# A change to a kernel

A Trainium2 kernel in Tile. Each change is traced through the code before it is run; then its result is given, and at the end why.

## The inputs

From the reference program:

~~~python
D_MODEL = 2048
BATCH = 1
SEQ = 512
DEPTH = 1
HEAD_DIM = 64
Q_BLOCK = 128
RMS_EPS = 1e-6
MASK_VALUE = -1e30
ALIBI_MAX_EXP = 8.0
FOX_HEADS = 7
NSA_HEADS = 8
NSA_KV_GROUPS = 2
NSA_CMP_LEN = 32
NSA_CMP_STRIDE = 16
NSA_SEL_BLOCK = 64
NSA_TOP_N = 16
NSA_WINDOW = 512
NSA_FORCE_SCORE = 1e4
DIL_CONFIGS = ((128, 1), (512, 4), (2048, 16))
DIL_HEADS_PER_GROUP = 3
DIL_HEADS = DIL_HEADS_PER_GROUP * len(DIL_CONFIGS)
DIFF_HEADS = 4
DIFF_QK_DIM = 64
DIFF_V_DIM = 2 * DIFF_QK_DIM
MIX_WIDTH = (FOX_HEADS + NSA_HEADS + DIL_HEADS) * HEAD_DIM + DIFF_HEADS * DIFF_V_DIM
D_FF = ((8 * D_MODEL + 3 * 256 - 1) // (3 * 256)) * 256
NSA_KV = NSA_KV_GROUPS * HEAD_DIM
N_IN = sum(w for _, w in IN_SPLITS)
kernel_name = 'hybrid_parallel_head_decoder'
_drawn_inputs = setup_inputs
def setup_inputs(seed: int = 0) -> dict:
    key = jax.random.key(seed)
    ks = jax.random.split(key, 18)
    D = D_MODEL
    def nrm(k, shape, scale):
        return jax.random.normal(k, shape, jnp.float32) * scale
    return {
        'x': nrm(ks[0], (BATCH, SEQ, D), 1.0),
        'c': nrm(ks[1], (BATCH, D), 1.0),
        'ada_w': nrm(ks[2], (DEPTH, D, 6 * D), 0.5 * D ** -0.5),
        'ada_b': nrm(ks[3], (DEPTH, 6 * D), 0.02),
        'norm_mix_g': 1.0 + nrm(ks[4], (DEPTH, D), 0.02),
        'norm_ffn_g': 1.0 + nrm(ks[5], (DEPTH, D), 0.02),
        'w_in': nrm(ks[6], (DEPTH, D, N_IN), D ** -0.5),
        'fox_f_bias': 3.0 + nrm(ks[7], (DEPTH, FOX_HEADS), 0.5),
        'nsa_cmp_w1': nrm(ks[8], (DEPTH, 2, NSA_CMP_LEN * HEAD_DIM, HEAD_DIM), (NSA_CMP_LEN * HEAD_DIM) ** -0.5),
        'nsa_cmp_w2': nrm(ks[9], (DEPTH, 2, HEAD_DIM, HEAD_DIM), 1.5 * HEAD_DIM ** -0.5),
        'nsa_cmp_pos': nrm(ks[10], (DEPTH, 2, NSA_CMP_LEN, HEAD_DIM), 0.1),
        'diff_lambda': nrm(ks[11], (DEPTH, 4, DIFF_QK_DIM), 0.1),
        'diff_subln_g': 1.0 + nrm(ks[12], (DEPTH, DIFF_V_DIM), 0.02),
        'w_out': nrm(ks[13], (DEPTH, MIX_WIDTH, D), MIX_WIDTH ** -0.5),
        'ffn_w_gate': nrm(ks[14], (DEPTH, D, D_FF), D ** -0.5),
        'ffn_w_up': nrm(ks[15], (DEPTH, D, D_FF), D ** -0.5),
        'ffn_w_down': nrm(ks[16], (DEPTH, D_FF, D), D_FF ** -0.5),
        'final_norm_g': 1.0 + nrm(ks[17], (D,), 0.02),
    }
def setup_inputs(seed=0):
    import zlib
    import numpy as np
    out = dict(_drawn_inputs(seed))
    spreads = {}
    factors = {'norm_mix_g': 8.0,
     'norm_ffn_g': 8.0,
     'fox_f_bias': 3.723,
     'nsa_cmp_pos': 8.0,
     'diff_lambda': 4.813,
     'diff_subln_g': 42.997,
     'final_norm_g': 8.208}
    for name, (base, spread) in spreads.items():
        noise = np.random.default_rng([zlib.crc32(name.encode()), seed]).standard_normal(out[name].shape)
        drawn = base * np.exp(spread * noise) if base else spread * noise
        out[name] = __import__('jax').numpy.asarray(drawn.astype(out[name].dtype))
    for name, factor in factors.items():
        out[name] = (out[name] * factor).astype(out[name].dtype)
    return out
~~~

## The kernel

This version passes the check below. Parts that the changes do not touch are left out, as marked.

~~~python
import math
from collections import deque
from contextlib import ExitStack
import numpy as np
import concourse.bass as bass
import concourse.tile as tile
from concourse import mybir
from concourse._compat import with_exitstack
from concourse.masks import make_identity
F32 = mybir.dt.float32
F32R = mybir.dt.float32r
AF = mybir.ActivationFunctionType
OP = mybir.AluOpType
AX = mybir.AxisListType
S, D, DFF, NIN = 512, 2048, 5632, 5919
KT = D // 128
TB = S // 128
HD = 64
EPS = 1e-6
DBG = None
NEG = -1e30
FOX_Q, FOX_K, FOX_V, FOX_F = 0, 448, 896, 1344
NSA_Q, CMP_K, GATE = 1351, 1863, 2631
DIL_Q, DIL_K, DIL_V = 2655, 3231, 3807
DIFF_Q, DIFF_K, DIFF_V = 4383, 4895, 5407
NSA_SLOPE = [float(np.float32(2.0 ** (-8.0 * h / 8))) for h in range(1, 9)]
DIL_SLOPE = [float(np.float32(2.0 ** (-8.0 * h / 9))) for h in range(1, 10)]
DIFF_SLOPE = [float(np.float32(2.0 ** (-8.0 * h / 4))) for h in range(1, 5)]
LAM_INIT = 0.8 - 0.6 * math.exp(-0.0)
class Stream:
    def __init__(self, nc, pool, raw_bufs, split_bufs):
        self.nc, self.pool = nc, pool
        self.items, self.loaded, self.his, self.los, self.pos = [], 0, 0, 0, 0
        self.rb, self.sb = raw_bufs, split_bufs
    def add(self, nk, ncol, parts, views=None, patch=None, use=None, keep=False):
        self.items.append(dict(nk=nk, ncol=ncol, parts=parts, views=views, patch=patch, use=use, keep=keep))
    def load(self, n):
        nc = self.nc
        while self.loaded < min(n, len(self.items)):
            it = self.items[self.loaded]
            raw = self.pool.tile([128, 512], F32, name="wraw", tag="wraw", bufs=self.rb)
            for r0, src in it.get("rows", ()):
                nc.sync.dma_start(raw[r0:r0 + 64], src)
            dst = raw[:, 0:it["nk"] * it["ncol"]].rearrange("p (k c) -> p k c", k=it["nk"])
            for c0, w, src in it["parts"]:
                nc.sync.dma_start(dst[:, :, c0:c0 + w], src)
            it["raw"] = raw
            self.loaded += 1
    def split_hi(self, n):
        nc = self.nc
        while self.his < min(n, len(self.items)):
# ... lines 52 to 55 left out
            else:
                it["hi"] = self.pool.tile([128, 512], F32R, name="whi", tag="whi", bufs=self.sb)
# ... lines 58 to 63 left out
    def split_lo(self, n):
        nc = self.nc
        self.split_hi(n)
        while self.los < min(n, len(self.items)):
            it = self.items[self.los]
            raw = it.pop("raw")
            if not it["use"]:
                it["lo"] = self.pool.tile([128, 512], F32R, name="wlo", tag="wlo", bufs=self.sb)
                w = it["nk"] * it["ncol"]
                for of, to in it["views"] or [(lambda t: t[:, 0:w],) * 2]:
                    nc.vector.tensor_tensor(to(it["lo"]), of(raw), to(it["hi"]).bitcast(F32), OP.subtract)
# ... lines 75 to 77 left out
            self.load(self.los + self.rb - it["keep"])
    def get(self):
        while True:
            it = self.items[self.pos]
            self.split_lo(self.pos + 1)
            self.pos += 1
            if not it["use"]:
                return it.pop("hi"), it.pop("lo"), it["nk"], it["ncol"]
    def ahead(self):
        n, p, q = 0, self.pos, self.pos
        while p < len(self.items) and n < self.sb - 2:
            if not self.items[p]["use"]:
                n, q = n + 1, p
            p += 1
        self.split_lo(q)
        self.split_hi(p)
class Pump:
    def __init__(self, width, held, base):
        self.width, self.held, self.base = width, held, base
        self.waiting, self.active, self.chain = deque(), [], deque(maxlen=6)
        self.now, self.credit, self.n, self.ended = 0.0, 0.0, 0, {0}
    def add(self, prep, steps, after=0, chained=False, wait=0.0):
        self.n += 1
        self.waiting.append(dict(prep=prep, steps=steps, n=self.n, after=after, chained=chained, wait=wait, done=0,
                                 due=0.0))
        return self.n
    def prepare(self, n):
        for u in list(self.waiting)[0:n]:
            if u["prep"]:
                u["prep"]()
                u["prep"], u["due"] = None, self.now + u["wait"]
    def may(self, u, due):
        if due and u["due"] > self.now:
            return False
        if u["chained"]:
            c = list(self.chain)
            if u in c:
                c = c[0:c.index(u)]
            if c and c[-1]["done"] <= u["done"]:
                return False
            for start, end, n in self.held:
                if u["done"] == start and sum(1 for v in c if start < v["done"] <= end) >= n:
                    return False
        return True
    def step(self, due=False):
        self.prepare(3)
        for u in self.active:
            if self.may(u, due):
                break
        else:
            for u in self.waiting:
                if u["chained"] or u["after"] in self.ended:
                    break
            else:
                u = None
            if not u or len(self.active) >= self.width or u["after"] not in self.ended or not self.may(u, due):
                return bool(self.active) and not due and self.force()
            self.waiting.remove(u)
            self.active.append(u)
            if u["chained"]:
                self.chain.append(u)
        self.go(u)
        return True
    def force(self):
        raise RuntimeError("attention's steps wait for each other")
    def go(self, u):
        try:
            cost, wait = next(u["steps"])
        except StopIteration as e:
            cost, wait = e.value
            self.active.remove(u)
            self.ended.add(u["n"])
        u["done"] += 1
        if u["n"] in self.ended:
            u["done"] = 99
        self.now += cost
        u["due"] = self.now + wait
        self.credit -= cost + self.base
    def run(self, us, ratio):
        self.now += us
        self.credit = min(self.credit + us * ratio, 1.5)
        while self.credit > 0 and self.step(True):
            pass
    def until(self, n):
        while n not in self.ended and self.step():
            pass
    def drain(self):
        while self.step():
            pass
BASE = 0.5
FOX_DIL = [("f0", "f1"), ("f2", "f3"), ("f4", "f5"), ("f6", "d2"), ("d0", "d1"), ("d3", "d4"), ("d6", "d7"), ("d5", "d8")]
def _cols(which, head):
    base = {"qf": FOX_Q, "kf": FOX_K, "vf": FOX_V, "qd": DIL_Q, "kd": DIL_K, "vd": DIL_V}[which + head[0]]
    return (HD, base + HD * int(head[1]))
PROJ = [([("k", 0), ("k", 1), ("k", 2)], [(384, FOX_K)]), ([("v", 0), ("v", 1), ("v", 2)], [(384, FOX_V)])]
PROJ += [([("q", p), ("k", p), ("v", p)], [_cols(w, h) for w in "qkv" for h in FOX_DIL[p]]) for p in range(3, 8)]
PROJ += [([("q", 8 + h), ("k", 8 + h), ("v", 8 + h)],
          [(128, DIFF_Q + 128 * h), (128, DIFF_K + 128 * h), (128, DIFF_V + 128 * h)]) for h in range(4)]
OUT_GROUPS = [(0, 3), (3, 3), (6, 3), (9, 3), (12, 4)]
FFN_CHUNKS = [range(4 * i, min(4 * i + 4, DFF // 256)) for i in range(6)]
FFN_ORDER = []
for _i, _ch in enumerate(FFN_CHUNKS):
    FFN_ORDER += [("gu", p) for p in _ch if _i == 0 or p != _ch[0]]
    if _i + 1 < len(FFN_CHUNKS):
        FFN_ORDER.append(("gu", FFN_CHUNKS[_i + 1][0]))
    FFN_ORDER.append(("down", [f for p in _ch for f in (2 * p, 2 * p + 1)], _i + 1 == len(FFN_CHUNKS)))
@with_exitstack
def block_kernel(ctx: ExitStack, tc: tile.TileContext, a, out):
# ... lines 186 to 189 left out
    const = ctx.enter_context(tc.tile_pool(name="const", bufs=1))
    dram = ctx.enter_context(tc.tile_pool(name="dram", bufs=1, space=bass.MemoryType.DRAM))
    psum = ctx.enter_context(tc.tile_pool(name="psum", bufs=1, space=bass.MemoryType.PSUM))
    main = ctx.enter_context(tc.tile_pool(name="main", bufs=1))
    ms = Stream(nc, main, 8, 6)
    before_ffn = ctx.enter_context(ExitStack())
    qk_pool = before_ffn.enter_context(tc.tile_pool(name="qk", bufs=1))
    def bank(tag, bufs=1):
        return psum.tile([128, 512], F32, name="ps_" + tag, tag=tag, bufs=bufs)
    def acc_bank():
        return bank("acc", 3)
    def mm(o, l, r, start, stop):
        nc.tensor.matmul(o, l, r, start=start, stop=stop)
    def mm3(o, lh, ll, rh, rl, first, last):
        mm(o, lh, rh, first, False)
        mm(o, lh, rl, False, False)
        mm(o, ll, rh, False, last)
    def rows(src, r0, nk, c0, ncol, ld):
        return bass.AP(tensor=src.tensor, offset=src.offset + r0 * ld + c0,
                       ap=[[ld, 128], [128 * ld, nk], [1, ncol]])
    early = ctx.enter_context(ExitStack())
    start_pool = early.enter_context(tc.tile_pool(name="start", bufs=1))
    def uv_tile(pool):
        return pool.tile([128, S], F32, name="uv", tag="uv", bufs=2)
# ... lines 214 to 217 left out
    QK_BUFS = 14
    def qk_tile():
        return qk_pool.tile([128, S], F32, name="qk", tag="qk", bufs=QK_BUFS)
    xn = []
    def x_load():
        t, g = divmod(len(xn), 4)
        xt = qk_tile()
        nc.sync.dma_start(xt, x[0, t * 128:(t + 1) * 128, 512 * g:512 * g + 512])
        xn.append(xt)
    for _ in range(QK_BUFS):
# ... lines 228 to 231 left out
    wf = const.tile([128, KT, 7], F32, name="wf")
    nc.scalar.dma_start(wf, rows(w_in, 0, KT, FOX_F, 7, NIN))
    fb = const.tile([128, 7], F32, name="fb")
    nc.scalar.dma_start(fb, a["fox_f_bias"][0:1, :].to_broadcast([128, 7]))
    nc.scalar.dma_start(lv, a["diff_lambda"])
    gsub = const.tile([128, 1], F32, name="gsub")
    nc.scalar.dma_start(gsub, a["diff_subln_g"].rearrange("l p -> p l"))
    ident = const.tile([128, 128], F32, name="ident")
    make_identity(nc, ident)
    ones = const.tile([128, 128], F32, name="ones")
    nc.vector.memset(ones, 1.0)
    esel = const.tile([128, 2], F32, name="esel")
# ... lines 244 to 246 left out
    def iota(t, pattern, base, cm):
        nc.gpsimd.iota(t, pattern=pattern, base=base, channel_multiplier=cm,
                       allow_small_or_imprecise_dtypes=True)
    def keep(t, pattern, base, cm, fill):
        nc.gpsimd.affine_select(t, t, pattern=pattern, compare_op=OP.is_ge, fill=fill, base=base,
                                channel_multiplier=cm)
    tri = const.tile([128, 128], F32, name="tri")
    nc.gpsimd.memset(tri, 0.0)
    keep(tri, [[-1, 128]], 0, 1, NEG)
    triu = const.tile([128, 128], F32, name="triu")
    nc.gpsimd.memset(triu, 1.0)
    keep(triu, [[1, 128]], 0, -1, 0.0)
    Tc = const.tile([128, TB, 32], F32, name="Tc")
    iota(Tc, [[-1024, TB], [128, 32]], 248, -8)
    keep(Tc, [[128, TB], [-16, 32]], -31, 1, NEG)
    rv = const.tile([128, TB], F32, name="rv")
# ... lines 263 to 268 left out
    pb = bank("pt", 2)
    nc.tensor.transpose(pb[:, 0:16], ce, ident[0:16, 0:16])
    ccol = const.tile([128, 16], F32, name="ccol")
    nc.vector.tensor_copy(ccol, pb[:, 0:16])
    pb = bank("pt", 2)
    nc.tensor.transpose(pb[:, 0:128], vecs, ident)
    vcol = const.tile([128, 128], F32, name="vcol")
    nc.vector.tensor_copy(vcol, pb[:, 0:128])
    b1p = const.tile([128, 2, 16], F32, name="b1p")
    nc.vector.tensor_scalar(b1p[:, 0], vcol[:, 16:32], 1.0, None, op0=OP.add)
    nc.vector.tensor_scalar(b1p[:, 1], vcol[:, 64:80], 1.0, None, op0=OP.add)
    A1 = const.tile([128, 16], F32, name="A1")
    H1 = const.tile([128, 16], F32, name="H1")
    G1 = const.tile([128, 16], F32, name="G1")
    A2 = const.tile([128, 16], F32, name="A2")
    H2 = const.tile([128, 16], F32, name="H2")
    def lam_col():
        nc.vector.tensor_tensor(lm, lv[:, 0:4:2], lv[:, 1:4:2], OP.mult)
        ls = const.tile([1, 2], F32, name="ls")
        nc.vector.tensor_reduce(ls, lm, axis=AX.X, op=OP.add)
        nc.scalar.activation(ls, ls, AF.Exp)
        nl = const.tile([1, 2], F32, name="nl")
# ... lines 291 to 293 left out
        pb = bank("pt", 2)
        mm(pb[:, 0:2], ones[0:1, :], nl, True, True)
        nlam = const.tile([128, 1], F32, name="nlam")
# ... lines 297 to 300 left out
    ADA_BUFS = 6
    ada_r = []
    def ada_load():
        n = len(ada_r)
        if n < 64:
            kp, sec, jq = n // 8, 1 - n % 2, (n % 8) // 2
            t = start_pool.tile([128, 4, 256], F32, name="adar", tag="adar", bufs=ADA_BUFS)
            nc.sync.dma_start(t, rows(ada_w, 512 * jq, 4, sec * D + 256 * kp, 256, 6 * D))
            ada_r.append(t)
    xT = start_pool.tile([128, KT, S], F32, name="xT")
    xTd = [dram.tile([128, S], F32, name=f"xTd{k}") for k in range(KT)]
    ssq = const.tile([128, TB, 4], F32, name="ssq")
    rs1 = const.tile([128, TB], F32, name="rs1")
# ... lines 314 to 332 left out
    def rstd_of(ss, n):
        nc.vector.tensor_scalar(ss, ss, 1.0 / n, EPS, op0=OP.mult, op1=OP.add)
        nc.scalar.activation(ss, ss, AF.Sqrt)
        nc.vector.reciprocal(ss, ss)
    rstd_of(rs1, D)
    rb = start_pool.tile([128, S], F32, name="rb")
    pb = bank("pt", 2)
# ... lines 340 to 346 left out
    def u_tiles(k):
        uh[k] = main.tile([128, S], F32R, name="uh", tag="uh", bufs=KT)
        ul[k] = main.tile([128, S], F32R, name="ul", tag="ul", bufs=KT)
    def u_hi(pool, k, src, rb, A, H):
        u_tiles(k)
        v = uv_tile(pool)
        nc.vector.scalar_tensor_tensor(v, src, A[:, k:k + 1], rb, op0=OP.mult, op1=OP.mult)
        nc.scalar.activation(uh[k], v, AF.Identity, bias=H[:, k:k + 1])
        return lambda: nc.vector.scalar_tensor_tensor(ul[k], v, H[:, k:k + 1], uh[k].bitcast(F32), op0=OP.add,
                                                      op1=OP.subtract)
    def ada_do(kp):
        pb = bank("pv")
        ac = start_pool.tile([128, 256], F32, name="ac", tag="ac", bufs=1)
# ... lines 360 to 373 left out
        R = start_pool.tile([128, 256], F32, name="R", tag="R", bufs=1)
        nc.scalar.copy(R, pb[:, 0:256])
        pb = bank("pv")
# ... lines 377 to 386 left out
    mixd = [dram.tile([128, S], F32, name=f"mixd{i}") for i in range(16)]
    cumd = dram.tile([8, S], F32, name="cumd")
    wdd = dram.tile([9, S], F32, name="wdd")
    G2 = {}
    mh, ml = [None] * 16, [None] * 16
    def ada_chunks():
        late = []
        def piece(sec, q, j, box):
            def use(raw):
                if j == 0:
                    box["acc"] = const.tile([128, 512], F32, name="aacc", tag="aacc", bufs=2)
                    nc.vector.tensor_scalar(box["acc"], raw, ccol[:, 0:1], None, op0=OP.mult)
                else:
                    nc.vector.scalar_tensor_tensor(box["acc"], raw, ccol[:, j:j + 1], box["acc"], op0=OP.mult, op1=OP.add)
                if j == 3 and late:
                    late.pop()()
                if j == 15:
                    late.append(lambda: finish(sec, q, box["acc"]))
            return use
# ... lines 406 to 430 left out
    spare = [lambda: bank("pt", 2)]
    ada_more = ada_chunks()
    def add_ada(n):
        for _ in range(n):
            f = next(ada_more, None)
            if f:
                f()
    def mix_use(k):
        def use(raw):
            mh[k] = main.tile([128, S], F32R, name="uh", tag="uh", bufs=KT)
            ml[k] = main.tile([128, S], F32R, name="ul", tag="ul", bufs=KT)
            if 7 <= k < 12:
                r = slice(64 if k == 7 else 0, 128)
                nc.vector.tensor_tensor(raw[r], raw[r], mix_w.pop()[r], OP.mult)
            nc.scalar.copy(mh[k], raw)
            nc.vector.tensor_tensor(ml[k], raw, mh[k].bitcast(F32), OP.subtract)
        return use
    mix_w = []
    def mix_items(k):
        if 7 <= k < 12:
            r = (2 * k - 15, 2 * k - 14)
            ms.add(1, 512, [], use=mix_w.append, keep=True)
            ms.items[-1]["rows"] = [(64 * i, wdd[h:h + 1, :].to_broadcast([64, S])) for i, h in enumerate(r) if h >= 0]
        ms.add(1, 512, [(0, 512, mixd[k][:, None, :])], use=mix_use(k))
    def main_items():
        n = 0
        for names, cols in PROJ:
            for k in range(KT):
                c0, ps = 0, []
                for w, c in cols:
                    ps.append((c0, w, rows(w_in, 128 * k, 1, c, w, NIN)))
                    c0 += w
                ms.add(1, 384, ps)
                add_ada(k % 8 < 6)
                while names is PROJ[-1][0] and n < k - 5:
                    mix_items(n)
                    n += 1
        for d0, nd in OUT_GROUPS:
            for k in range(KT):
                ms.add(1, 128 * nd, [(0, 128 * nd, rows(a["w_out"], 128 * k, 1, 128 * d0, 128 * nd, D))])
                while d0 == 0 and n < min(12, k + 11):
                    mix_items(n)
                    n += 1
                add_ada(1)
        for chunk in FFN_ORDER:
            if chunk[0] == "gu":
                for k in range(KT):
                    ms.add(1, 512, [(0, 256, rows(a["ffn_w_gate"], 128 * k, 1, 256 * chunk[1], 256, DFF)),
                                    (256, 256, rows(a["ffn_w_up"], 128 * k, 1, 256 * chunk[1], 256, DFF))])
                    add_ada(chunk[1] > 0)
            else:
                for dc in range(4):
                    for f in chunk[1]:
                        ms.add(1, 512, [(0, 512, rows(a["ffn_w_down"], 128 * f, 1, 512 * dc, 512, D))])
    def f_patch(k):
        def patch(hi, lo):
            if lo is None:
                nc.scalar.copy(hi[:, 280:287], wf[:, k, :])
                return
            nc.vector.tensor_tensor(lo[:, 280:287], wf[:, k, :], hi[:, 280:287].bitcast(F32), OP.subtract)
        return patch
    def start_banks():
        return [acc_bank() for _ in range(3)] + [bank("sc", 2), bank("sc", 2), bank("pt", 2), bank("pt", 2)]
# ... lines 494 to 505 left out
    part = {1: [], 2: []}
# ... lines 507 to 514 left out
    def ada_step():
        while plan and plan[0][0] <= slot[0]:
            next(plan.popleft()[1])
        slot[0] += 1
# ... lines 519 to 547 left out
    att = att_stack.enter_context(tc.tile_pool(name="att", bufs=1))
    cmp_k, cmp_v, slc_k, slc_vT, win_k, win_vT, gfT = part[1]
    nsa_q, fox_q = part[2][0:4], part[2][4:7]
    T8 = att.tile([128, 512], F32, name="T8")
    iota(T8, [[8, 512]], -8 * 384, -8)
    keep(T8, [[-1, 512]], 384, 1, NEG)
    T0 = att.tile([128, 256], F32, name="T0")
# ... lines 555 to 557 left out
    T1 = att.tile([128, 128], F32, name="T1")
    iota(T1, [[32, 128]], 0, -32)
    keep(T1, [[-1, 128]], 0, 1, NEG)
    T2 = att.tile([128, 128], F32, name="T2")
# ... lines 562 to 565 left out
    def att_tile(tag, bufs, shape=(128, 512)):
        return att.tile(list(shape), F32, name="at_" + tag, tag=tag, bufs=bufs)
    def v_tile():
        return att_tile("v", 5)
    def b_tile():
        return att_tile("b", 4)
    def stage_tile():
        return att_tile("stage", 2)
    pump = Pump(6, [(0, 2, 2), (2, 3, 2)], BASE)
    def unit(subs, pv, cols, start=True, stop=True, weight=None, extra=None, fin=None, save=()):
# ... lines 576 to 598 left out
        for i, h, b in save:
            nc.gpsimd.tensor_copy(dmx[:, h, b:b + 1], st[:, i:i + 1])
            nc.gpsimd.tensor_copy(dzz[:, h, b:b + 1], st[:, 4 + i:5 + i])
        yield 0, 2.4 + 1.7e-3 * n
        pts = []
        for i, sb in enumerate(subs):
            m = sb["n"]
            pb = bank("pt", 2)
            for j in range(m // 128):
                nc.tensor.transpose(pb[:, 128 * j:128 * j + 128], ps[i][:, 128 * j:128 * j + 128], ident)
            pt = att_tile("pT", 4)
            (nc.vector.tensor_copy if i and m > 128 else nc.scalar.copy)(pt[:, 0:m], pb[:, 0:m])
            pts.append(pt)
        yield 0.9e-3 * n, 1.3
        if "o" not in pv:
            pv["o"] = bank("pv")
        o = pv["o"]
        for j in range(max(sb["n"] for sb in subs) // 128):
            for i, sb in enumerate(subs):
                h, nb = sb["half"], sb["n"] // 128
                if j < nb:
                    mm(o[64 * h:64 * h + 64, cols], sb["v"](j), pts[i][:, 128 * j:128 * j + 128],
                       start and j == 0, stop and j == nb - 1)
        if extra:
            extra(o)
# ... lines 624 to 638 left out
        for h, m, _ in heads:
            nc.scalar.dma_start(mixd[m // 2][64 * (m % 2):64 * (m % 2) + 64, :], sg[64 * h:64 * h + 64, :])
    def prep_once(f):
        done = []
        def g():
            if not done:
                done.append(1)
                f()
        return g
    G = att_tile("G", 1, (128, TB, 24))
    cq8 = att_tile("cq8", 1, (128, TB, 7))
    def gates():
        pb = bank("pt", 2)
# ... lines 652 to 679 left out
        pb = bank("pt", 2)
# ... lines 681 to 685 left out
        pb = bank("pt", 2)
# ... lines 687 to 692 left out
    def turn(src, dst):
        pb = bank("pt", 2)
        for j in range(TB):
            nc.tensor.transpose(pb[:, 128 * j:128 * j + 128], src[:, 128 * j:128 * j + 128], ident)
        nc.vector.tensor_copy(dst, pb)
        yield from ()
        return 0.44, 0
# ... lines 700 to 716 left out
    def compress():
        pb = bank("pt", 2)
        nc.tensor.transpose(pb[:, 0:32], cp, ident[0:32, 0:32])
        pos = att_tile("pos", 1, (128, 32))
# ... lines 721 to 723 left out
                for r in range(2):
                    eng = nc.scalar.copy if r else nc.vector.tensor_copy
                    eng(tk2[s][64 * r:64 * r + 64, 256 * g:256 * g + 256], src[64 * g:64 * g + 64, r:S:2])
        yield 0.1, 2.5
        pb = bank("sc", 2)
        for j in range(16):
            for s in range(2):
                rhs = tk2[s].rearrange("p (g i) -> p g i", g=2)[:, :, j:j + 241:8]
                mm(pb[64 * s:64 * s + 64, 0:62], w1t[s][j // 8][:, 64 * (j % 8):64 * (j % 8) + 64], rhs, j == 0, j == 15)
        yield 2.5, 0
        for j in range(16):
            for s in range(2):
# ... lines 736 to 754 left out
        pb = bank("sc", 2)
        mm(pb[:, 0:62], w2d, xg[0:64, 0:62], True, True)
        nc.vector.tensor_copy(kcT[:, :, 0:31], pb[:, 0:62].rearrange("p (g c) -> p g c", g=2))
        pb = bank("sc", 2)
# ... lines 759 to 807 left out
    def alibi(slopes, T):
        tiles = []
        def prep():
            for sl in slopes:
                t = b_tile()
                n = T.shape[-1]
                nc.gpsimd.tensor_scalar(t[:, 0:n], T, sl, None, op0=OP.mult)
                tiles.append(t)
        return tiles, prep_once(prep)
    def nsa_pair(t):
        tiles, prep = alibi([NSA_SLOPE[t], NSA_SLOPE[4 + t]], T8)
        pv = {}
# ... lines 820 to 827 left out
                def extra(o, t=t, cols=cols):
                    for s in range(2):
                        mm(o[64 * s:64 * s + 64, cols], vc4[32 * t:32 * t + 32, s, :], pTc[32 * t:32 * t + 32, s, cols],
                           False, True)
# ... lines 832 to 838 left out
    pd = {(w, p): dram.tile([128, S], F32, name=f"pd_{w}{p}") for w in "qkv" for p in range(12)}
    PERM = (None, 4, 16)
    def order_of(p, half):
        if p >= 8 or FOX_DIL[p][half][0] == "f":
            return 0
        return int(FOX_DIL[p][half][1]) // 3
    def permuted(eng, dst, src, g):
        if g == 0:
            eng(dst, src)
        else:
            eng(dst.rearrange("p (r m) -> p r m", r=PERM[g]), src.rearrange("p (m r) -> p r m", r=PERM[g]))
    def keep_tile(key, pb):
        t = qk_tile()
        g = [order_of(key[1], s) for s in range(2)]
        if g[0] == g[1]:
            permuted(nc.scalar.copy, t, pb, g[0])
        else:
            for s in range(2):
                r = slice(64 * s, 64 * s + 64)
                permuted(nc.scalar.copy, t[r], pb[r], g[s])
        nc.scalar.dma_start(pd[key], t)
    dmx = att_tile("dmx", 1, (128, 9, TB))
    dzz = att_tile("dzz", 1, (128, 9, TB))
    def fetch(p, box):
        def prep():
            for w in "qkv":
                box[w] = qk_tile()
                nc.sync.dma_start(box[w], pd[w, p])
        return prep_once(prep)
    def turn_box(box):
        box["vn"] = v_tile()
        return (yield from turn(box["v"], box["vn"]))
    def add_pair(p):
        box, pv = {}, {}
        pump.add(fetch(p, box), turn_box(box), wait=5.0)
        heads = [(h[0], int(h[1])) for h in FOX_DIL[p]]
        C = [None, None]
        for i in range(TB):
            cols = slice(128 * i, 128 * i + 128)
            subs, bs, save = [], [None, None], []
            def prep(i=i, bs=bs):
                for s, (kind, h) in enumerate(heads):
                    if kind == "f":
                        if C[s] is None:
                            C[s] = att_tile("c", 2)
                            nc.sync.dma_start(C[s], cumd[h:h + 1, :].to_broadcast([128, S]))
                        n = 128 * (i + 1)
                        t = b_tile()
                        nc.gpsimd.tensor_scalar(t[:, 0:n], C[s][:, 0:n], cq8[:, i, h:h + 1], None, op0=OP.add)
                        nc.gpsimd.tensor_tensor(t[:, n - 128:n], t[:, n - 128:n], tri, OP.add)
                        bs[s] = t
                    else:
                        if C[s] is None:
                            T = (T0, T1, T2)[h // 3]
                            C[s] = b_tile()
                            nc.gpsimd.tensor_scalar(C[s][:, 0:T.shape[-1]], T, DIL_SLOPE[h], None, op0=OP.mult)
                        bs[s] = C[s]
# ... lines 896 to 917 left out
    def dil_weights():
        def turned(src, g):
            pb = bank("pt", 2)
            for b in range(TB):
                nc.tensor.transpose(pb[0:3, 128 * b:128 * b + 128], src[:, 3 * g:3 * g + 3, b], ident)
            if g == 0:
                return pb[0:3], lambda t: t[0:3]
            r = (None, 4, 16)[g]
            return pb[0:3].rearrange("p (r m) -> p r m", r=r), lambda t: t[0:3].rearrange("p (m r) -> p r m", r=r)
# ... lines 927 to 951 left out
    def diff_units(h):
        tiles, prep = alibi([DIFF_SLOPE[h]], T8)
        pv, box = {}, {}
        pump.add(fetch(8 + h, box), turn_box(box), wait=5.0)
        def one(i):
            n = 128 * (i + 1)
            cols = slice(128 * i, 128 * i + 128)
            st = att_tile("st", 8, (128, 12))
            ps = []
            for s in range(2):
                r = slice(64 * s, 64 * s + 64)
                pb = bank("sc", 2)
                mm(pb[:, 0:n], box["q"][r, cols], box["k"][r, 0:n], True, True)
                p = att_tile("p", 4)
                nc.vector.tensor_tensor_reduce(p[:, 0:n], pb[:, 0:n], tiles[0][:, 384 - 128 * i:512], 1.0, -3e38, OP.add,
                                               OP.max, accum_out=st[:, s:s + 1])
                ps.append(p)
            nc.vector.tensor_scalar(st[:, 2:4], st[:, 0:2], -0.125, None, op0=OP.mult)
            yield 3.4e-3 * n, 1.2 + 2.4e-3 * n
            for s in range(2):
                nc.scalar.activation(ps[s][:, 0:n], ps[s][:, 0:n], AF.Exp, bias=st[:, 2 + s:3 + s], scale=0.125,
                                     accum_out=st[:, 4 + s:5 + s])
            nc.vector.reciprocal(st[:, 6:8], st[:, 4:6])
            nc.vector.tensor_tensor(st[:, 7:8], st[:, 7:8], nlam, OP.mult)
            p = ps[0][:, 0:n]
            nc.vector.tensor_scalar(p, p, st[:, 6:7], None, op0=OP.mult)
            nc.vector.scalar_tensor_tensor(p, ps[1][:, 0:n], st[:, 7:8], p, op0=OP.mult, op1=OP.add)
            yield 0, 2.6 + 4e-3 * n
            pb = bank("pt", 2)
            for j in range(i + 1):
                nc.tensor.transpose(pb[:, 128 * j:128 * j + 128], p[:, 128 * j:128 * j + 128], ident)
            pt = att_tile("pT", 4)
            nc.scalar.copy(pt[:, 0:n], pb[:, 0:n])
            yield 0.9e-3 * n, 1.3
            if "o" not in pv:
                pv["o"] = bank("pv")
            o = pv["o"]
            for j in range(i + 1):
                mm(o[:, cols], pt[:, 128 * j:128 * j + 128], box["vn"][:, 128 * j:128 * j + 128], j == 0, j == i)
            if i == TB - 1:
                pv["s"] = stage_tile()
                nc.scalar.copy(pv["s"], o)
            return 1.7e-3 * n, 0
        def norm():
            o = pv["s"]
            ss = att_tile("oss", 2, (128, TB))
            for i in range(TB):
                jk = att_tile("jk", 1, (128, 128))
                nc.scalar.activation(jk, o[:, 128 * i:128 * i + 128], AF.Square, accum_out=ss[:, i:i + 1])
            rstd_of(ss, 128)
            for i in range(TB):
                oi = o[:, 128 * i:128 * i + 128]
                nc.vector.tensor_scalar(oi, oi, ss[:, i:i + 1], None, op0=OP.mult)
            yield 0, 5
            pb = bank("pt", 2)
            for i in range(TB):
                nc.tensor.transpose(pb[:, 128 * i:128 * i + 128], o[:, 128 * i:128 * i + 128], ident)
            sg = stage_tile()
            nc.scalar.activation(sg, pb, AF.Copy, scale=gsub)
            nc.scalar.dma_start(mixd[12 + h], sg)
            return 0.44, 0
        for i in range(TB):
            last = pump.add(prep, one(i), 0, True, 1.5)
        return pump.add(None, norm(), last)
    def weights_still(bk, rh, rl, ntile, done, ratio, want=None):
        k = 0
        while k < KT:
            if want:
                want(k)
            hi, lo, nk, ncol = ms.get()
            for kk in range(nk):
                for n in range(ntile):
                    b = slice(ncol * kk + 128 * n, ncol * kk + 128 * n + 128)
                    mm3(bk[n], hi[:, b], lo[:, b], rh[k], rl[k], k == 0, k == KT - 1)
                    if n == 0 and kk == 0:
                        ms.ahead()
                    if k == KT - 1:
                        done(n, bk[n])
                    pump.run(0.65, ratio)
                k += 1
    def data_still(bk, lh, ll, ks, done, by_tile):
        def one(t, n, hi, lo):
            b = slice(128 * t, 128 * t + 128)
            mm3(bk[t], lh[ks[n]][:, b], ll[ks[n]][:, b], hi, lo, n == 0, n == len(ks) - 1)
            if n == len(ks) - 1:
                done(t, bk[t])
        if by_tile:
            ws = [ms.get()[0:2] for _ in ks]
            for t in range(TB):
                for n in range(len(ks)):
                    one(t, n, *ws[n])
            return
        for n in range(len(ks)):
            hi, lo, _, _ = ms.get()
            for t in range(TB):
                one(t, n, hi, lo)
                if t == 0:
                    ms.ahead()
    RATIO = 1.1
    for p in range(3):
        nc.scalar.dma_start(pd["q", p], fox_q[p])
    diff_end = [0] * 4
    def attend(g):
        if g == 1:
            for p in range(3):
                add_pair(p)
        elif 2 <= g < 7:
            add_pair(g + 1)
            if g == 6:
                dilw.append(pump.add(None, dil_weights()))
        elif g >= 7:
            diff_end[g - 7] = diff_units(g - 7)
    dilw = []
    for g, (keys, _) in enumerate(PROJ):
        weights_still([acc_bank() for _ in range(3)], uh, ul, 3, lambda n, pb: keep_tile(keys[n], pb), RATIO,
                      want=lambda k: attend(g - 1) if k == 5 else None)
        if g == 9:
            pump.until(dilw[0])
    mraw = {}
    def mix_late(k):
        if k == 5:
            attend(10)
        for i in range(4):
            if i not in mraw and (diff_end[i] and diff_end[i] in pump.ended or k >= 12 + i) and (i < 2 or i - 2 in mraw and mraw[i - 2] is None):
                pump.until(diff_end[i])
                t = att_tile("c", 2)
                nc.gpsimd.dma_start(t, mixd[12 + i])
                mraw[i] = (t, k)
            if mraw.get(i) and (k >= mraw[i][1] + 4 or k >= 12 + i - 2):
                mix_use(12 + i)(mraw[i][0])
                mraw[i] = None
    held = []
    weights_still([acc_bank() for _ in range(3)], mh, ml, 3, lambda n, pb: held.append(pb), 1.3, want=mix_late)
    pump.drain()
    if DBG: DBG(nc, mixd=mixd, wdd=wdd)
    before_ffn.close()
    ffn = ctx.enter_context(tc.tile_pool(name="ffn", bufs=1))
    nat = ffn.tile([128, TB, D], F32, name="nat")
    g2b = ffn.tile([128, D], F32, name="g2b")
    G2["g2"] = g2b
    ht_stack = ExitStack()
    htp = ht_stack.enter_context(tc.tile_pool(name="ht", bufs=1))
    rb2 = htp.tile([128, S], F32, name="rb2")
    sacc = htp.tile([128, S], F32, name="sacc")
    hT = [htp.tile([128, S], F32, name=f"hT{d}") for d in range(KT)]
# ... lines 1097 to 1099 left out
    turn_no = [0]
    def next_four():
        turn_no[0] += 1
        if turn_no[0] % 2:
            spare[0] = acc_bank
            return [bank("sc", 2), bank("sc", 2), bank("pt", 2), bank("pt", 2)]
        spare[0] = lambda: bank("sc", 2)
        return [acc_bank(), acc_bank(), acc_bank(), bank("pv")]
    def out_done(d0):
        def done(n, pb):
            d = d0 + n
            nc.vector.scalar_tensor_tensor(hT[d], pb, G1[:, d:d + 1], hT[d], op0=OP.mult, op1=OP.add)
            if d == 0:
                nc.scalar.activation(sacc, hT[d], AF.Square)
                return
            sq = ffn.tile([128, S], F32, name="tmp", tag="tmp", bufs=4)
            nc.scalar.activation(sq, hT[d], AF.Square)
            if d == KT - 1:
                last_sq.append(sq)
                nc.scalar.activation(rb2[:, 0:1], ones[:, 0:1], AF.Sqrt)
            else:
                nc.vector.tensor_tensor(sacc, sacc, sq, OP.add)
        return done
    last_sq = []
    def natural(t, g):
        pb = spare[0]()
        for j in range(4):
            nc.tensor.transpose(pb[:, 128 * j:128 * j + 128], hT[4 * g + j][:, 128 * t:128 * t + 128], ident)
        nc.scalar.copy(nat[:, t, 512 * g:512 * g + 512], pb)
        yield from ()
        return 0.44, 0
    def first_out(k):
        if 4 <= k < 7:
            out_done(0)(k - 4, held[k - 4])
    turned = 0
    for d0, nd in OUT_GROUPS[1:]:
        weights_still(next_four(), mh, ml, nd, out_done(d0), 0.2, want=first_out if d0 == 3 else None)
        pump.drain()
        if 4 * turned + 4 <= d0 + nd < KT:
            for t in range(TB):
                pump.add(None, natural(t, turned))
            turned += 1
    rs2 = htp.tile([128, TB], F32, name="rs2")
    dg2 = uv_tile(htp).rearrange("p (t c) -> p t c", t=TB)
    pb = bank("pt", 2)
    for t in range(TB):
        b = slice(128 * t, 128 * t + 128)
        mm(pb[:, 2 * t:2 * t + 2], sacc[:, b], ones[:, 0:2], True, False)
        mm(pb[:, 2 * t:2 * t + 2], last_sq[0][:, b], ones[:, 0:2], False, True)
# ... lines 1149 to 1152 left out
    spare[0] = acc_bank
# ... lines 1154 to 1164 left out
    def u_next(k):
        if k + 2 < KT:
            second[k + 2] = u_hi(htp, k + 2, hT[k + 2], rb2, A2, H2)
        if k + 1 < KT:
            second[k + 1]()
    hid = {}
    hid_pool = [None]
    def gu_done(p, bk):
        def done(n, pb):
            if n < 2:
                return
            i = n - 2
            s = ffn.tile([128, S], F32, name="tmp", tag="tmp", bufs=4)
            nc.scalar.activation(s, bk[i], AF.Silu)
            nc.vector.tensor_tensor(s, s, pb, OP.mult)
            h = hid_pool[0].tile([128, S], F32R, name="hh", tag="hh", bufs=10)
            l = hid_pool[0].tile([128, S], F32R, name="hl", tag="hl", bufs=10)
            nc.scalar.copy(h, s)
            nc.vector.tensor_tensor(l, s, h.bitcast(F32), OP.subtract)
            hid[2 * p + i] = (h, l)
        return done
    gfb = []
    fss = ffn.tile([128, TB, 4], F32, name="fss")
    frs = ffn.tile([128, TB], F32, name="frs")
    def down_done(dc, last):
        def done(t, pb):
            cs = slice(512 * dc, 512 * dc + 512)
            s = ffn.tile([128, S], F32, name="tmp", tag="tmp", bufs=4)
            nc.vector.tensor_tensor(s, pb, g2b[:, cs], OP.mult)
            nc.vector.tensor_tensor(nat[:, t, cs], nat[:, t, cs], s, OP.add)
            if last:
                j = ffn.tile([128, S], F32, name="tmp", tag="tmp", bufs=4)
                nc.scalar.activation(j, nat[:, t, cs], AF.Square, accum_out=fss[:, t, dc:dc + 1])
                (nc.gpsimd if dc < 3 else nc.vector).tensor_tensor(nat[:, t, cs], nat[:, t, cs], gfb[dc], OP.mult)
                if dc == 3:
                    r = frs[:, t:t + 1]
                    nc.vector.tensor_reduce(r, fss[:, t, :], axis=AX.X, op=OP.add)
                    rstd_of(r, D)
                    for q in range(2):
                        c2 = slice(1024 * q, 1024 * q + 1024)
                        if q:
                            nc.vector.tensor_scalar(nat[:, t, c2], nat[:, t, c2], r, None, op0=OP.mult)
                        else:
                            nc.scalar.activation(nat[:, t, c2], nat[:, t, c2], AF.Copy, scale=r)
                        (nc.sync if q else nc.gpsimd).dma_start(out[0, 128 * t:128 * t + 128, c2], nat[:, t, c2])
        return done
    for step in FFN_ORDER:
        if step[0] == "gu":
            bk = next_four()
            done = gu_done(step[1], bk)
            if hid_pool[0] is None:
# ... lines 1216 to 1218 left out
                hid_pool[0] = ctx.enter_context(tc.tile_pool(name="hid", bufs=1))
# ... lines 1220 to 1223 left out
        else:
            hh = {f: hid[f][0] for f in step[1]}
            hl = {f: hid[f][1] for f in step[1]}
            if step[2]:
                for dc in range(4):
                    gfb.append(main.tile([128, S], F32, name="gfb", tag="uh", bufs=KT))
# ... lines 1230 to 1234 left out
_INS = ['x', 'c', 'ada_w', 'ada_b', 'norm_mix_g', 'norm_ffn_g', 'w_in', 'fox_f_bias', 'nsa_cmp_w1', 'nsa_cmp_w2',
        'nsa_cmp_pos', 'diff_lambda', 'diff_subln_g', 'w_out', 'ffn_w_gate', 'ffn_w_up', 'ffn_w_down', 'final_norm_g']
def kernel(**inputs):
# ... lines 1238 to 1241 left out
    for name in _INS:
        v = np.ascontiguousarray(inputs[name])
        arrays[f"in_{name}_dram"] = v
        aps[name] = nc.dram_tensor(f"in_{name}_dram", v.shape, mybir.dt.from_np(v.dtype), kind="ExternalInput").ap()
    out = nc.dram_tensor("out_0_dram", (1, S, D), F32, kind="ExternalOutput").ap()
# ... lines 1247 to 1251 left out
~~~

## The check

Each version is built for the chip and then run in the instruction-level simulator with its race detector on. The run must end, and the outputs must be finite and agree with the reference within bounds. A version can fail by a data race, a semaphore race, a deadlock, NaN or inf, wrong values, a read of memory that it has not written, or a refusal by the build. The simulator fills memory that was never written with NaN and refuses most reads of bytes that still belong to an earlier tile. Tile gives a tile its slot at its first write; tiles of one tag take their slots in the order in which the code first writes them, while other ready work may be reordered; a deadlock over slots is found when the kernel is built.

## Change 1, to the kernel above

~~~diff
--- before.py
+++ after.py
@@ -113,12 +113,14 @@
             c = list(self.chain)
             if u in c:
                 c = c[0:c.index(u)]
-            if c and c[-1]["done"] <= u["done"]:
+            if c and (c[-1]["done"] <= u["done"] or due and u["done"] == 0 and c[-1]["done"] == 1 and c[-1]["due"] > self.now):
                 return False
             for start, end, n in self.held:
                 if u["done"] == start and sum(1 for v in c if start < v["done"] <= end) >= n:
                     return False
         return True
+    def more(self):
+        return any(u["chained"] for u in self.waiting)
     def step(self, due=False):
         self.prepare(3)
         for u in self.active:
@@ -153,9 +155,9 @@
         self.now += cost
         u["due"] = self.now + wait
         self.credit -= cost + self.base
-    def run(self, us, ratio):
+    def run(self, us, ratio, most=1.5):
         self.now += us
-        self.credit = min(self.credit + us * ratio, 1.5)
+        self.credit = min(self.credit + us * ratio, most)
         while self.credit > 0 and self.step(True):
             pass
     def until(self, n):
@@ -165,6 +167,7 @@
         while self.step():
             pass
 BASE = 0.5
+TAIL_RATIO = 1.1
 FOX_DIL = [("f0", "f1"), ("f2", "f3"), ("f4", "f5"), ("f6", "d2"), ("d0", "d1"), ("d3", "d4"), ("d6", "d7"), ("d5", "d8")]
 def _cols(which, head):
     base = {"qf": FOX_Q, "kf": FOX_K, "vf": FOX_V, "qd": DIL_Q, "kd": DIL_K, "vd": DIL_V}[which + head[0]]
@@ -173,7 +176,9 @@
 PROJ += [([("q", p), ("k", p), ("v", p)], [_cols(w, h) for w in "qkv" for h in FOX_DIL[p]]) for p in range(3, 8)]
 PROJ += [([("q", 8 + h), ("k", 8 + h), ("v", 8 + h)],
           [(128, DIFF_Q + 128 * h), (128, DIFF_K + 128 * h), (128, DIFF_V + 128 * h)]) for h in range(4)]
-OUT_GROUPS = [(0, 3), (3, 3), (6, 3), (9, 3), (12, 4)]
+EARLY_K = 14
+OUT_GROUPS = [(0, 3, 0, EARLY_K), (3, 2, 0, EARLY_K), (0, 3, EARLY_K, KT), (3, 2, EARLY_K, KT), (5, 3, 0, KT), (8, 4, 0, KT),
+              (12, 4, 0, KT)]
 FFN_CHUNKS = [range(4 * i, min(4 * i + 4, DFF // 256)) for i in range(6)]
 FFN_ORDER = []
 for _i, _ch in enumerate(FFN_CHUNKS):
@@ -465,13 +470,13 @@
                 while names is PROJ[-1][0] and n < k - 5:
                     mix_items(n)
                     n += 1
-        for d0, nd in OUT_GROUPS:
-            for k in range(KT):
+        for d0, nd, ka, kb in OUT_GROUPS:
+            for k in range(ka, kb):
                 ms.add(1, 128 * nd, [(0, 128 * nd, rows(a["w_out"], 128 * k, 1, 128 * d0, 128 * nd, D))])
-                while d0 == 0 and n < min(12, k + 11):
+                while n < min(12, k + 11):
                     mix_items(n)
                     n += 1
-                add_ada(1)
+                add_ada(d0 != 5 or k > 2)
         for chunk in FFN_ORDER:
             if chunk[0] == "gu":
                 for k in range(KT):
@@ -609,7 +614,7 @@
             pt = att_tile("pT", 4)
             (nc.vector.tensor_copy if i and m > 128 else nc.scalar.copy)(pt[:, 0:m], pb[:, 0:m])
             pts.append(pt)
-        yield 0.9e-3 * n, 1.3
+        yield 0.9e-3 * n, 2.0
         if "o" not in pv:
             pv["o"] = bank("pv")
         o = pv["o"]
@@ -724,7 +729,7 @@
                 for r in range(2):
                     eng = nc.scalar.copy if r else nc.vector.tensor_copy
                     eng(tk2[s][64 * r:64 * r + 64, 256 * g:256 * g + 256], src[64 * g:64 * g + 64, r:S:2])
-        yield 0.1, 2.5
+        yield 0.1, 6
         pb = bank("sc", 2)
         for j in range(16):
             for s in range(2):
@@ -848,7 +853,7 @@
         else:
             eng(dst.rearrange("p (r m) -> p r m", r=PERM[g]), src.rearrange("p (m r) -> p r m", r=PERM[g]))
     def keep_tile(key, pb):
-        t = qk_tile()
+        t = att_tile("kt", 3)
         g = [order_of(key[1], s) for s in range(2)]
         if g[0] == g[1]:
             permuted(nc.scalar.copy, t, pb, g[0])
@@ -863,7 +868,7 @@
         def prep():
             for w in "qkv":
                 box[w] = qk_tile()
-                nc.sync.dma_start(box[w], pd[w, p])
+                nc.gpsimd.dma_start(box[w], pd[w, p])
         return prep_once(prep)
     def turn_box(box):
         box["vn"] = v_tile()
@@ -982,7 +987,7 @@
                 nc.tensor.transpose(pb[:, 128 * j:128 * j + 128], p[:, 128 * j:128 * j + 128], ident)
             pt = att_tile("pT", 4)
             nc.scalar.copy(pt[:, 0:n], pb[:, 0:n])
-            yield 0.9e-3 * n, 1.3
+            yield 0.9e-3 * n, 2.0
             if "o" not in pv:
                 pv["o"] = bank("pv")
             o = pv["o"]
@@ -1013,22 +1018,19 @@
         for i in range(TB):
             last = pump.add(prep, one(i), 0, True, 1.5)
         return pump.add(None, norm(), last)
-    def weights_still(bk, rh, rl, ntile, done, ratio, want=None):
-        k = 0
-        while k < KT:
+    def weights_still(bk, rh, rl, ntile, done, ratio, want=None, ks=(0, KT)):
+        for k in range(*ks):
             if want:
                 want(k)
-            hi, lo, nk, ncol = ms.get()
-            for kk in range(nk):
-                for n in range(ntile):
-                    b = slice(ncol * kk + 128 * n, ncol * kk + 128 * n + 128)
-                    mm3(bk[n], hi[:, b], lo[:, b], rh[k], rl[k], k == 0, k == KT - 1)
-                    if n == 0 and kk == 0:
-                        ms.ahead()
-                    if k == KT - 1:
-                        done(n, bk[n])
-                    pump.run(0.65, ratio)
-                k += 1
+            hi, lo, _, _ = ms.get()
+            for n in range(ntile):
+                b = slice(128 * n, 128 * n + 128)
+                mm3(bk[n], hi[:, b], lo[:, b], rh[k], rl[k], k == 0, k == KT - 1)
+                if n == 0:
+                    ms.ahead()
+                if k == KT - 1:
+                    done(n, bk[n])
+                pump.run(0.65, ratio, 3.0 if k >= KT - 3 else 1.5)
     def data_still(bk, lh, ll, ks, done, by_tile):
         def one(t, n, hi, lo):
             b = slice(128 * t, 128 * t + 128)
@@ -1068,20 +1070,28 @@
         if g == 9:
             pump.until(dilw[0])
     mraw = {}
-    def mix_late(k):
-        if k == 5:
+    def mix_late(step):
+        if step == 5:
             attend(10)
         for i in range(4):
-            if i not in mraw and (diff_end[i] and diff_end[i] in pump.ended or k >= 12 + i) and (i < 2 or i - 2 in mraw and mraw[i - 2] is None):
-                pump.until(diff_end[i])
-                t = att_tile("c", 2)
-                nc.gpsimd.dma_start(t, mixd[12 + i])
-                mraw[i] = (t, k)
-            if mraw.get(i) and (k >= mraw[i][1] + 4 or k >= 12 + i - 2):
+            if i not in mraw and (i < 2 or mraw.get(i - 2) == 0):
+                if step >= (8 + i if i < 2 else 2 * EARLY_K):
+                    pump.until(diff_end[i])
+                if diff_end[i] and diff_end[i] in pump.ended:
+                    t = att_tile("c", 2)
+                    nc.gpsimd.dma_start(t, mixd[12 + i])
+                    mraw[i] = (t, step)
+            if mraw.get(i) and step >= min(mraw[i][1] + 3, 2 * EARLY_K):
                 mix_use(12 + i)(mraw[i][0])
-                mraw[i] = None
-    held = []
-    weights_still([acc_bank() for _ in range(3)], mh, ml, 3, lambda n, pb: held.append(pb), 1.3, want=mix_late)
+                mraw[i] = 0
+    held = [acc_bank() for _ in range(3)]
+    weights_still(held, mh, ml, 3, None, TAIL_RATIO, want=mix_late, ks=(0, EARLY_K))
+    while pump.more():
+        pump.step()
+    held += [bank("sc", 2), bank("sc", 2)]
+    weights_still(held[3:5], mh, ml, 2, None, TAIL_RATIO, want=lambda k: mix_late(EARLY_K + k), ks=(0, EARLY_K))
+    while mraw.get(3) != 0:
+        mix_late(2 * EARLY_K)
     pump.drain()
     if DBG: DBG(nc, mixd=mixd, wdd=wdd)
     before_ffn.close()
@@ -1129,16 +1139,25 @@
         yield from ()
         return 0.44, 0
     def first_out(k):
-        if 4 <= k < 7:
-            out_done(0)(k - 4, held[k - 4])
+        if k < 1:
+            for n in range(5):
+                out_done(0)(n, held[n])
+    for bk, part in ((held[0:3], OUT_GROUPS[2]), (held[3:5], OUT_GROUPS[3])):
+        weights_still(bk, mh, ml, len(bk), lambda n, pb: None, 0, ks=part[2:4])
     turned = 0
-    for d0, nd in OUT_GROUPS[1:]:
-        weights_still(next_four(), mh, ml, nd, out_done(d0), 0.2, want=first_out if d0 == 3 else None)
+    for d0, nd, _, _ in OUT_GROUPS[4:]:
+        if d0 == 5:
+            spare[0] = lambda: bank("sc", 2)
+            bk = [bank("pt", 2), bank("pt", 2), bank("pv")]
+        else:
+            bk = next_four()
+        weights_still(bk, mh, ml, nd, out_done(d0), 0.4, want=first_out if d0 == 5 else None)
         pump.drain()
-        if 4 * turned + 4 <= d0 + nd < KT:
+        while 4 * turned + 4 <= d0 + nd < KT:
             for t in range(TB):
                 pump.add(None, natural(t, turned))
             turned += 1
+    turn_no[0] = 0
     rs2 = htp.tile([128, TB], F32, name="rs2")
     dg2 = uv_tile(htp).rearrange("p (t c) -> p t c", t=TB)
     pb = bank("pt", 2)
~~~

### Trace

1. Hunks in order.
 - `may`: with `due`, a unit at `done == 0` also holds back while its predecessor is at 1 and not due. `more()` reports waiting chained units.
 - `run`: credit cap `most`.
 - `TAIL_RATIO`, `EARLY_K = 14`; `OUT_GROUPS` become seven entries with k ranges.
 - `main_items`: stream order follows those ranges; `add_ada(d0 != 5 or k > 2)`.
 - Longer yields in `unit`, `compress`, `one`.
 - `keep_tile`: tag "kt", 3 slots in att, instead of "qk". `fetch`: gpsimd queue.
 - `weights_still`: `ks` range, `nk` loop gone.
 - `mix_late`: rewritten over steps 0 to 28. `held`: three acc plus two sc banks, live across the FFN pool change.
 - `first_out`, two finishing partial groups, d0=5 on pt, pt, pv; `turn_no[0] = 0`.

2. Do stream items still match their consumers? Items per output group run k=0..13 (ncol 384), 0..13 (256), 14..15 (384), 14..15 (256), then 16 each at 384, 512, 512. The consumers run `ks=(0, EARLY_K)` with 3, then with 2 tiles, then `ks=part[2:4]` on `OUT_GROUPS[2]` and `[3]`, then `OUT_GROUPS[4:]`. Same order and widths: `slice(128 * n, 128 * n + 128)` ends at 384, 256 and 512. Every item consumed by `weights_still` that is printed is added with nk 1, so the removed `kk` loop loses nothing. Columns are 0..2, 3..4, 5..7, 8..11, 12..15: sixteen in all.

3. Is accumulation whole across the split? `k == 0` gives start once, in the early part; `k == KT - 1` gives stop once, at k=15. Between, flags are off, and the Trainium skill's PSUM page says such a matmul adds where the bit is set. A second start in the same bank would break it. Acc is used by held only. After the early groups the other users are pump units on pt and pv and `finish` on `spare`, which is still pt. So no start falls in these five banks. `done=None` is never called, because k stops at 13.

4. Can a score still want an sc bank once held takes both? `while pump.more()` runs until no chained unit waits. A started unit has run its first step, and `one` takes `bank("sc", 2)` only there. Diff head 3 is added at `step == 5`, inside the first early group, so all chained units are known by then. Compress and NSA precede them. The remaining steps use pt, pv and stage. In `unit` the score lines are left out, but fox and dilated pairs precede the diff heads in the queue. The loop cannot spin: while a chained unit waits here, `step` without due either moves or calls `force`, and the oldest active unit has no predecessor to hold it. Closed by `more`.

5. Are mh[12..15] written before use? i=0: at the latest step 8, `pump.until` and the load; `mix_use` at step 11, before k=12. i=1: load at 9, use at 12, before k=13. i=2, 3 are needed first at k=14 of the finishing groups; `while mraw.get(3) != 0: mix_late(2 * EARLY_K)` forces them: at step 28, min(31, 28) = 28, so load and use come in one call, 2 then 3. `mraw[i] = 0` is falsy and stays in the dict, so no repeat. Each mixd load follows `diff_end[i] in pump.ended`, so the norm's store is already emitted. Tag "c" has two slots; tile i waits for i-2 to be split. No ring there.

6. mixd[0..11] load through the stream. At group 9, k=15, `ahead` reaches four weights on and `load` eight items more: w3, a3, w4, a4, w5, a5, w6, mix 0. So mixd[0] is the only one read before `pump.until(dilw[0])`, and pair 0 was queued at group 2. The later ones load after that wait. Longer yields slow the pairs by a few microseconds against 48 × 0.65 = 31 µs per group, and pair 7 enters at group 7, so its end stays well before group 10. What `dil_weights` waits for internally is left out.

7. Slots of qk serve, among others, 14 part tiles, then three per fetch. `keep_tile` no longer takes any, so demand only falls. Could a gpsimd fetch wait on a tile whose reader needs a later gpsimd bias? `prepare` emits preps in queue order, and 14 slots hold four pairs, so the replaced tile's biases come before. kt: three tiles per group, each released by its scalar DMA; the next three come a group later. The DRAM dependency between store and fetch is tracked by Tile, and store is emitted first (`attend(g - 1)` at k=5). kt adds 3 × 2 KiB per partition; the total cannot be formed because att has left-out tiles. That remains the open place.

8. Final banks. Before d0=5 the pump is drained, so pt, pt, pv are free. `first_out(0)` emits the five held evacuations before the first `ms.get` of the group, so a `finish` on `spare` sc afterwards waits on releases already in the program. G1: 132 pieces in projection, 32 in the early and finishing groups, 164 in all; the old code read G1 with about 150 added, so its sections are earlier. d0=8: `next_four` at turn 1 gives sc, sc, pt, pt, spare acc; natural for turned 0 and 1 goes to acc. d0=12: turn 2 gives acc×3, pv, spare sc. hT[0..7] are complete when those natural units are added after d0=5.

9. Ada pieces: the old count was 132 + 80 = 212; now 132 + 77 = 209. If sections are 64 pieces each, three are finished at 196, within the out groups. The remaining 47 fit into the 64 slots of gate/up p=1..4, which precede the first down group. The piece order is left out. `turn_no[0] = 0` keeps the parity that four calls used to leave.

10. `out_done` order: d=0 writes sacc first, then d=1..4, 5..7 and on; d=15 goes to `last_sq`. The `part` name is rebound after its last printed use. The two early groups share `mix_late` with offset 14, so `step == 5` fires once.

11. Weighing: the riskiest access is the partial sums in two sc banks and three acc banks, kept while attention ends; `while pump.more()` and the constant start at `k == 0` close it. The SBUF growth of 6 KiB and hidden generators remain as the only doubts, the former as a possible refusal of the build. A pass is forecast.

Verdict before the run: it passes the check (chance of passing: 75 in 100).

### Result

The version passed the check.

## Why change 1 passed

A near version produced NaN or inf:

~~~text
NonfiniteError: mixd15_349 has 65536 nan elements, 100%
~~~

From that version to this one:

~~~diff
--- before.py
+++ after.py
@@ -1078,5 +1078,5 @@
                 if step >= (8 + i if i < 2 else 2 * EARLY_K):
                     pump.until(diff_end[i])
-                if diff_end[i] in pump.ended:
+                if diff_end[i] and diff_end[i] in pump.ended:
                     t = att_tile("c", 2)
                     nc.gpsimd.dma_start(t, mixd[12 + i])
~~~

The easiest place to break is the load of `mixd[15]` in `mix_late`. `diff_end = [0] * 4`, and entry 3 is filled only by `attend(10)` at `step == 5`, while `Pump` starts with `self.ended = {0}`. So before step 5 `diff_end[3] in pump.ended` is true although diff head 3 has not been queued.

The new schedule can ask that early. Heads 0 and 1 may load at step 0 or 1 and be used 3 steps later, which sets `mraw[1] = 0`; the test for i = 3 then opens at step 3 or 4. The near version, with the bare membership test, would there emit `nc.gpsimd.dma_start(t, mixd[12 + i])` ahead of the store in `norm`, so no write precedes the read for Tile to order. The message fits: mixd15 is NaN in all 65536 = 128 × 512 elements, memory never written. The exact step is likely, not printed.

`if diff_end[i] and diff_end[i] in pump.ended:` makes 0 fail, so a load waits for a real unit number whose unit has ended. The old kernel carried the same guard. The rule comes from the code; the NaN fill is the checker's. On a chip the early load would take stale DRAM bytes (not run).

The trace in hindsight. Step 5 decided it, but with a hole. Its words "Each mixd load follows `diff_end[i] in pump.ended`, so the norm's store is already emitted" reach a conclusion that is true of this version, but do not hold as an argument: that test alone is the near version's line, and it holds for the initial 0 because `ended` starts as {0}. The true guard is `diff_end[i] and` in front. Step 4 had the needed fact, that head 3 is added at `step == 5`, yet it was not joined to step 5. The counts recompute: 132 + 77 = 209, 256 − 209 = 47, min(31, 28) = 28. The pass settles the open space doubt over `kt` for this build and simulator run. Step 6's claim about when pairs end and step 9's section size rested on estimates or left-out lines.

To carry over. When a change rewrites a test that a recorded unit number is in a finished set, check whether the number's initial value is already in that set and whether the new schedule can ask before the unit is queued.
